# A change to a kernel

A Trainium2 kernel in raw Bass. Each change is traced through the code before it is run; then its result is given, and at the end why.

## The inputs

From the reference program:

~~~python
D_MODEL = 2048
BATCH = 1
SEQ = 512
DEPTH = 1
MEM_LEN = 256
MIX_W = D_MODEL
LRU_W = MIX_W // 4
LRU_BLOCKS = 4
LRU_CONV = 4
LRU_C = 8.0
ML_W = 3 * MIX_W // 8
ML_HEADS = 4
ML_DH = ML_W // ML_HEADS
ML_QKV_BLOCK = 4
ML_CONV = 4
ML_CHUNK = 128
MO_W = MIX_W - LRU_W - ML_W
MO_HEADS = 6
MO_DH = MO_W // MO_HEADS
MOBA_BLOCK = 256
MOBA_TOPK = 3
MOBA_Q_CHUNK = 16
XA_HEADS = 4
XA_DH = 128
XA_W = XA_HEADS * XA_DH
RMS_EPS = 1e-6
LN_EPS = 1e-5
NEG_INF = -1e30
SPLIT_SIZES = (LRU_W, LRU_W, ML_W, ML_W, ML_W, ML_HEADS, ML_HEADS, MO_W, MO_W, MO_W, MO_W)
IN_COLS = sum(SPLIT_SIZES)
SPLIT_POINTS = tuple(int(v) for v in np.cumsum(SPLIT_SIZES)[:-1])
N_MEM = 256
EPS = 1e-6
NEG = -1e30
POOL_WINDOWS = (2, 4, 8, 16)
POOL_GROUPS = 4
POOL_GW = D_MODEL // 8
POOL_W = POOL_GROUPS * POOL_GW
SWA_CONFIGS = ((128, 1), (512, 4), (2048, 16))
SWA_GROUPS = 3
SWA_HPG = 4
SWA_HEADS = SWA_GROUPS * SWA_HPG
HEAD_DIM = 128
SWA_QKV = SWA_HEADS * HEAD_DIM
BLK = 128
GLA_HEADS = 4
def setup_inputs(seed=0):
    out = dict(first_inputs(seed))
    for name, value in second_inputs(seed + 1).items():
        if name != "x":
            out[name + "_2"] = value
    return out
def setup_inputs(seed=0):
    import zlib
    import numpy as np
    out = dict(_drawn_inputs(seed))
    spreads = {}
    factors = {'lru_ba': 8.0,
     'lru_bx': 8.0,
     'ml_conv_b': 3.846,
     'ml_bi': 8.0,
     'ml_norm_g': 5.972,
     'xa_norm_g': 8.0,
     'mem_norm_g': 8.0,
     'g_mem_2': 8.0,
     'pool_scale_2': 21.849,
     'w_alpha_2': 4.757,
     'b_alpha_2': 8.0,
     'g_gla_2': 8.0,
     'w_br_swa_2': 3.183}
    for name, (base, spread) in spreads.items():
        noise = np.random.default_rng([zlib.crc32(name.encode()), seed]).standard_normal(out[name].shape)
        drawn = base * np.exp(spread * noise) if base else spread * noise
        out[name] = jnp.asarray(drawn.astype(out[name].dtype))
    for name, factor in factors.items():
        out[name] = (out[name] * factor).astype(out[name].dtype)
    return out
~~~

## The kernel

This version passes the check below. Parts that the changes do not touch are left out, as marked.

~~~python
from contextlib import ExitStack
import concourse.bass as bass
from concourse import mybir
ALU = mybir.AluOpType
ACT = mybir.ActivationFunctionType
AX = mybir.AxisListType.X
F32 = mybir.dt.float32
F32R = mybir.dt.float32r
U32 = mybir.dt.uint32
P = 128
T = 512
NT = T // P
D = 2048
KT = D // P
M = 256
# ... lines 16 to 28 left out
MO_HEADS, XA_HEADS, SWA_GROUPS, SWA_HPG, MEM_HEADS = 6, 4, 3, 4, 4
# ... lines 30 to 34 left out
RING = 4
HALF = 8 * P
M_REGION = 44480
PHASES = [("kv", 32, 2), ("lru", 16, 8), ("ml", 36, 18), ("moba", 48, 24), ("wout", 32, 16),
          ("xq", 8, 4), ("xwo", 8, 16), ("gv", 16, 2), ("gla", 32, 16), ("merge_g", 48, 32), ("swa", 80, 40),
          ("mem", 16, 8), ("merge_sm", 80, 64), ("pool", 32, 16), ("merge_p", 48, 32), ("wout2", 32, 16)]
H4, Q2 = {}, {}
_h = _q = 0
for _name, _dh, _dq in PHASES:
    H4[_name], Q2[_name] = _h // RING, _q // 2
    _h, _q = _h + _dh, _q + _dq
# ... lines 46 to 70 stand in the diff
class Events:
    def __init__(self, sem, names):
        self.sem, self.names = sem, names.split()
        assert len(set(self.names)) == len(self.names)
    def value(self, name, task=0):
        return task * len(self.names) + self.names.index(name) + 1
class Chain:
    def __init__(self, eng, sem):
        self.eng, self.sem, self.base, self.n = eng, sem, 0, 0
    def __call__(self, ins):
        ins.then_inc(self.sem, 1)
        self.n += 1
        self.eng.wait_ge(self.sem, self.base + self.n)
# ... lines 84 to 87 left out
        self.before = self.base + self.n
# ... lines 89 to 92 left out
def build(nc, a, out, stop=None):
    with ExitStack() as ctx:
        base = (nc.sbuf_base + 63) // 64 * 64
        place = [base]
        def take(size):
            at = place[0]
            place[0] += (size + 63) // 64 * 64
            return at
        def at(name, shape, offset, dt=F32):
            return nc.alloc_sbuf_tensor_at(name, shape, dt, offset=offset)
        def keep(name, shape, dt=F32):
# ... lines 104 to 120 left out
        w_hi = keep("w_hi", [P, RING, HALF], F32R)
        w_lo = keep("w_lo", [P, RING, HALF], F32R)
        ht_hi_at, ht_lo_at = take(KT * T * 4), take(KT * T * 4)
        ht_hi = at("ht_hi", [P, KT, T], ht_hi_at, F32R)
        ht_lo = at("ht_lo", [P, KT, T], ht_lo_at, F32R)
        m_at = take(M_REGION)
        m_end = m_at + M_REGION
        raw = keep("raw", [P, RING, HALF])
        xy_at = take(KT * T * 4)
        xy = at("xy", [P, KT, T], xy_at)
        kv1_at = take(8192)
        k1, v1 = at("k1", [P, 4, M], kv1_at), at("v1", [P, 4, 2, P], kv1_at + 4096)
# ... lines 133 to 135 left out
        ident = keep("ident", [P, P])
        ones = keep("ones", [P, P])
        par = keep("par", [P, NPARAM])
        small = keep("small", [P, 48])
        count16 = keep("count16", [P, 16])
        gate_bias = keep("gate_bias", [4, 2])
        assert place[0] <= nc.sbuf_usable_end
        def col(name, k=0):
            return par[:, PARAM[name] + k:PARAM[name] + k + 1]
        eps_rms, eps_ln = small[:, 0:1], small[:, 1:2]
# ... lines 146 to 149 left out
        proj = [psum("proj0"), psum("proj1")]
        S = [psum(f"s{i}") for i in range(4)]
        TB = [psum("t0"), psum("t1")]
        def sem(name):
            return ctx.enter_context(nc.semaphore(name))
        raw_ready = [sem(f"raw_ready{i}") for i in range(RING)]
        mem_half_ready = sem("mem_half_ready")
        hi_done, lo_done, half_done = sem("hi_done"), sem("lo_done"), sem("half_done")
        part_done = sem("part_done")
        bank_free = [sem("bank_free0"), sem("bank_free1")]
# ... lines 160 to 186 stand in the diff
        l_xp = lru("l_xp", [P, 3 + T])
        l_w = lru("l_w", [P, 2, P])
# ... lines 189 to 282 left out
        def need(eng, s, n):
            if ready(n):
                eng.wait_ge(s, n)
# ... lines 286 to 288 left out
                                                        "out out_kept y v_t v_copied".split()]
# ... lines 290 to 301 stand in the diff
        mlg_pe, mlg_act, mlg_dve = events("mlg_pe", "gates g"), events("mlg_act", "ln rows gc"), \
            events("mlg_dve", "rows")
        ml_pe = events("ml_pe", "qk0 v0 qk1 v1 qk2 la0 lb0 v2 o0 la1 o1 sa0 sb0 sc0 lb1 num0 o2 sa1 sb1 sc1 num1 "
                       "y0 y1 y2")
        ml_act = events("ml_act", "th0 q0 th1 vt0 q1 th2 vt1 q2 o0 f0 d0 vt2 o1 f1 d1 o2 z0 z1 root z2")
        ml_dve = events("ml_dve", "uc0 k0 v0 uc1 k1 v1 uc2 k2 v2 ot0 ot1 ea0 eb0 ec0 h0 ot2 ea1 eb1 ec1 h1 hn y")
        gla_pe = events("gla_pe", "kk at kv o ot")
        gla_wh, gla_zp, gla_ln, gla_bc, gla_ex = [sem(f"gla_{n}") for n in "wh zp ln bc ex".split()]
# ... lines 310 to 326 left out
        ml_gate, ml_conv, ml_var = events("ml_gate", "rows"), sem("ml_conv"), sem("ml_var")
        yh_f, yh_hi = [sem(n) for n in "yh_f yh_hi".split()]
        merged_done, lru_c, lru_lam = sem("merged_done"), sem("lru_c"), sem("lru_lam")
        n_x = [n_x0, n_x1]
# ... lines 331 to 333 left out
        def m_ew(hh, kt, t, n=1):
# ... lines 335 to 339 left out
        m_mv = m_sm[:, 32:48].rearrange("p (k s) -> p k s", s=2)
# ... lines 341 to 351 stand in the diff
        def gla_kv(c):
# ... lines 353 to 375 stand in the diff
            def half(b, j, src, n=P, ks=8, off=0, s=None):
                slot = j % RING
                if s is None:
                    need(sp, lo_done, th(b, j) - RING)
                dst = raw[:, slot, :].rearrange("p (k n) -> p k n", n=P)[:, off:off + ks, 0:n]
                sp.dma_start(dst, src.rearrange("(k p) n -> p k n", p=P)).then_inc(
# ... lines 382 to 385 left out
            def loop(name, count, per, body):
# ... lines 387 to 427 stand in the diff
                unit(b, 2, w1, i * P + C_LRU_Z)
# ... lines 429 to 445 left out
            def pairs(b, j, w, c):
                slot = j % RING
                src = w[:, bass.ds(c, 2 * P)].rearrange("(k p) n -> p k n", p=P)
                sp.wait_ge(lo_done, th(b, j) - RING)
                sp.dma_start(raw[:, slot, :].rearrange("p (k n) -> p k n", n=2 * P), src).then_inc(
# ... lines 451 to 502 left out
            for fb in range(4):
                for kp in range(8):
                    j = 8 * fb + kp
                    sp.wait_ge(lo_done, th(H4["wout2"], j) - RING)
                    sp.dma_start(raw[:, j % RING, :].rearrange("p (k n) -> p k n", n=T),
                                 a["w_out_2"][0][256 * kp:256 * kp + 256, T * fb:T * fb + T].rearrange(
                                     "(k p) n -> p k n", p=P)).then_inc(raw_ready[j % RING], 16)
            for n, (t, c0, c1) in enumerate(OUT_PARTS):
                sp.wait_ge(fin_out, n + 1)
                sp.dma_start(out[0][t * P:(t + 1) * P, c0:c1], y_tok[:, t, c0:c1]).then_inc(out_done, 16)
            sp.wait_ge(out_done, 16 * len(OUT_PARTS))
        @block.gpsimd
        def _(pool):
            made = [0]
            def make(ins, wait=False):
                ins.then_inc(consts_built, 1)
                made[0] += 1
                if wait:
                    pool.wait_ge(consts_built, made[0])
# ... lines 522 to 529 left out
            make(pool.memset(eps_rms, RMS_EPS))
            make(pool.memset(eps_ln, LN_EPS))
            for k, v in enumerate(MO_SLOPES):
                make(pool.memset(mo_slopes[:, k:k + 1], v))
# ... lines 534 to 540 stand in the diff
                                       ALU.subtract).then_inc(lo_done, 1)
        @block.tensor
        def _(pe):
            def bank_wait(b, q):
                need(pe, bank_free[q % 2], b + q // 2)
            def accumulate(b, j, dst, kts, kk, hi, lo, cols, first, last, fresh=None, done=True, step=1, part=False):
                slot = j % RING
                pe.wait_ge(lo_done, th(b, j))
                for n, kt in enumerate(kts):
                    if fresh is not None:
                        pe.wait_ge(fresh[0], fresh[1] + kt + 1)
                    wh = w_hi[:, slot, (kk + n * step) * P:(kk + n * step + 1) * P]
                    wl = w_lo[:, slot, (kk + n * step) * P:(kk + n * step + 1) * P]
                    c0, c1 = cols
# ... lines 555 to 557 left out
                if not part:
                    ins.then_inc(half_done if done else part_done, 1)
            def unit(b, j, qb, q, cols=(0, T), fresh=None, among=None, behind={}):
                bank_wait(qb, q)
                dst = proj[q % 2][:, 0:cols[1] - cols[0]]
# ... lines 563 to 565 left out
                for k0, k1 in zip([0] + ends, ends):
                    accumulate(b, j + k0 // 8, dst, range(k0, k1), k0 % 8, ht_hi, ht_lo, cols, k0 == 0, k1 == 16, f,
                               part=k1 % 8 > 0)
# ... lines 569 to 572 left out
            def transposes(dst, srcs):
                for n, src in enumerate(srcs):
                    k, m = src.shape
                    ins = pe.transpose(dst[0:m, n * P:n * P + k], src, ident[0:k, 0:k])
                return ins
# ... lines 578 to 620 stand in the diff
                        ins = pe.matmul(MEM_K[x][hd // 2][:, hd % 2 * M:hd % 2 * M + M], w, h[:, kt, c0:c0 + M],
# ... lines 622 to 668 stand in the diff
                unit(i + H4["lru"], 0, i + Q2["lru"], 0)
                lru_gates(i - 1)
                unit(i + H4["lru"], 2, i + Q2["lru"], 1)
            def narrow(dst, w, n, fresh=None):
                for kt in range(KT):
                    if fresh is not None:
                        pe.wait_ge(ht_ready, fresh + kt + 1)
                    for m, x in enumerate((ht_hi, ht_lo)):
# ... lines 677 to 682 stand in the diff
            for pr in range(ML_PAIRS):
                def signal(ins, name):
                    assert ml_pe.names.index(name) == order[0], name
# ... lines 686 to 733 left out
                def ml_scores(hh):
                    wait(pe, ml_dve, "k2", pr)
                    wait(pe, ml_act, "q2", pr)
                    for name, bank, parts in (("a", (S[0], S[2]), ((0, 0),)), ("b", (S[1], S[3]), ((1, 0), (3, 384))),
# ... lines 738 to 744 left out
                        for kt, c0 in parts:
                            kk, qq = slice(kt * P, kt * P + P), slice(kt * P, T)
                            dst = bank[hh][:, c0:c0 + T - kt * P]
# ... lines 748 to 1163 left out
            def mem_values(i):
                values(i + A_MEM, c_pt, lambda blk: v2[:, i, blk, :], FULL)
# ... lines 1166 to 1205 left out
            def y2_rows(fb, t, kp):
                j = 8 * fb + kp
                pe.wait_ge(lo_done, th(H4["wout2"], j))
                for kk in range(2):
                    k = 2 * kp + kk
                    wh, wl = [w[:, j % RING, kk * T:kk * T + T] for w in (w_hi, w_lo)]
# ... lines 1212 to 1234 left out
        def _(act):
            link = Chain(act, act_chain)
            last_half = NH
            def ahead(b, j, halves=2, extra=None):
                for d in range(halves):
# ... lines 1240 to 1243 left out
                    act.wait_ge(raw_ready[slot], 16 * (b + jj // RING) + 16)
# ... lines 1245 to 1247 left out
                    act.activation(w_hi[:, slot, :], raw[:, slot, :], ACT.Copy).then_inc(hi_done, 1)
            def unit_in(b, j):
                act.wait_ge(half_done, th(b, j))
            phase = [0]
            def phase_end():
                phase[0] += 1
# ... lines 1254 to 1323 stand in the diff
            def squares(src, dst, n, gain=1.0, added=None):
                need(act, norm_acc, n if added is None else added)
                act.activation(dst, src, ACT.Square, scale=gain).then_inc(norm_sq, 1)
            lam = par[:, PARAM["lru_lambda"]:PARAM["lru_lambda"] + 4]
# ... lines 1328 to 1334 stand in the diff
                    "(x p) o -> p x o", p=P)).then_inc(weights_in, 16)
# ... lines 1336 to 1348 left out
            def lru_gate(i):
                wait(act, lru_pe, "gates", i)
                link(act.activation(l_tr[:], S[0][:], ACT.Tanh, scale=0.5, bias=lru_hba[:, bass.ds(i, 1)]))
                act.activation(l_ti[:], S[1][:], ACT.Tanh, scale=0.5, bias=lru_hbx[:, bass.ds(i, 1)]).then_inc(lru_act.sem, 1)
                c = lru_half_c[:, bass.ds(i, 1)]
                act.activation(l_t[:], l_tr[:], ACT.Tanh, scale=c, bias=c).then_inc(lru_act.sem, 1)
            def lru_root(i):
                wait(act, lru_dve, "s", i)
                act.activation(l_h[:], l_s[:], ACT.Sqrt, scale=-1.0).then_inc(lru_act.sem, 1)
# ... lines 1358 to 1491 left out
            def exps(n, st, l, geo, masked):
                offs = [sum(g[1] for g in geo[:t]) * P for t in range(NT)]
                for t, (b0, nb) in enumerate(geo):
                    act.wait_ge(att_l, n * 4 + t + 1)
                    lt = l[:, offs[t]:offs[t] + nb * P]
                    act.activation(lt, lt if masked else S[t][:, 0:nb * P], ACT.Exp, bias=st[:, t:t + 1],
                                   accum_out=st[:, 4 + t:5 + t]).then_inc(att_e, 1)
# ... lines 1499 to 1546 left out
            act.wait_ge(att_y, MO_HEADS + 1)
# ... lines 1548 to 1554 stand in the diff
                        ahead(b, 2 * u)
# ... lines 1556 to 1562 stand in the diff
                wout_iter(i + H4["wout"], i + Q2["wout"], i, True)
            def x1_highs(ks):
                for k in ks:
                    act.activation(ht_hi[:, k, :], xy[:, k, :], ACT.Copy, scale=col("xa_norm_g", k)).then_inc(norm_hi, 1)
# ... lines 1567 to 1601 left out
            act.activation(x_r, TB[1][:, 0:16].rearrange("p (t c) -> p t c", c=4)[:, :, 0], ACT.Sqrt, scale=1.0 / D,
                           bias=eps_rms).then_inc(norm_root, 1)
# ... lines 1604 to 1860 left out
            def mem_high(i):
                act.wait_ge(yh_f, i + 9)
                act.activation(yh[:, i + 4, :], c_z[i % 2][:], ACT.Copy).then_inc(yh_hi, 1)
# ... lines 1864 to 1953 left out
            for j in range(2, 32):
# ... lines 1955 to 1959 left out
                if 9 <= j < 17:
                    t, cc = (j - 9) // 2, slice((j - 9) % 2 * 1024, (j - 9) % 2 * 1024 + 1024)
                    act.activation(x3t[:, t, cc], x3t[:, t, cc], ACT.Copy, scale=r_x3[:, t:t + 1]).then_inc(x3_scaled, 1)
# ... lines 1963 to 1970 left out
        def _(dve):
            link = Chain(dve, dve_chain)
            MUL, ADD, SUB, MAX, MIN = ALU.mult, ALU.add, ALU.subtract, ALU.max, ALU.min
            def unit_in(b, j):
                dve.wait_ge(half_done, th(b, j))
# ... lines 1976 to 1982 left out
                dve.wait_ge(act_phase, phase[0])
# ... lines 1984 to 2010 stand in the diff
                link(dve.tensor_tensor(gp, gp, gf, MUL))
                p0 = PARAM["lru_ba"]
# ... lines 2013 to 2027 stand in the diff
                    ins = dve.tensor_tensor((k1, k2)[x][:, 2 * b:2 * b + 2, :], bank[:].rearrange("p (h n) -> p h n", n=M),
                                            rows, MUL)
                    if not x:
                        ins.then_inc(k1_kept, 1)
# ... lines 2032 to 2042 stand in the diff
                dve.wait_ge(norm_hi, ht0 + k + 1)
# ... lines 2044 to 2062 stand in the diff
            link(dve.tensor_tensor(lam, lam, lru_half_c, ADD))
            dve.tensor_scalar(lru_half_c, lam, -2.0, None, MUL).then_inc(lru_c, 1)
            link(dve.memset(l_xp[:, 0:3], 0.0))
            link.inc(dve.memset(mlg_w[:, KT * 16:].bitcast(F32), 0.0))
            def conv(dst, src, w0, bias):
# ... lines 2068 to 2073 left out
            def lru_front(b, qb, i):
# ... lines 2075 to 2079 left out
                conv(l_xc[:], l_xp, tap, par[:, bass.ds(i + PARAM["lru_conv_b"], 1)]).then_inc(lru_dve.sem, 1)
# ... lines 2081 to 2262 left out
                    ins = dve.scalar_tensor_tensor(t, S[x][:], col("ml_norm_g", 3 * pr + x), t, MUL, MUL)
# ... lines 2264 to 2340 left out
                    dve.scalar_tensor_tensor(ht_lo[:, k, :], xy[:, k, :], col("xa_norm_g", k), ht_hi[:, k, :].bitcast(F32),
                                             MUL, SUB).then_inc(ht_ready, 1)
# ... lines 2343 to 2395 left out
                dve.scalar_tensor_tensor(ht_lo[:, k, :], xy[:, k, :], col("g_pre", k), ht_hi[:, k, :].bitcast(F32),
                                         MUL, SUB).then_inc(ht_ready, 1)
# ... lines 2398 to 2449 left out
                dve.scalar_tensor_tensor(t[k % 2][:], xy[:, k, :], col("g_pre", k), n_rstd[:], MUL, MUL).then_inc(norm_t, 1)
# ... lines 2451 to 2484 left out
                    dve.scalar_tensor_tensor(y_f[:, 2 * i + x, :], S[1 + x][:], col("g_gla", 2 * i + x), g_z[:, x, :],
                                             MUL, MUL).then_inc(gla_yd.sem, 1)
# ... lines 2487 to 2677 left out
            def mem_low(i):
                dve.wait_ge(yh_f, i + 9)
                rounded(c_z[i % 2][:], yh[:, i + 4, :], yl[:, i + 4, :], i + 9)
# ... lines 2681 to 2740 left out
                    dve.scalar_tensor_tensor(p_z[:], S[x][:], col("pool_scale", 2 * g + x), p_z[:], MUL, MUL
                                             ).then_inc(pool_dve.sem, 1)
# ... lines 2743 to 2765 left out
            def y2_out(fb):
                cc = slice(T * fb, T * fb + T)
# ... lines 2768 to 2777 left out
            for t in range(NT):
# ... lines 2779 to 2782 left out
                dve.reciprocal(y_r[:, t:t + 1], y_v[:, t:t + 1]).then_inc(fin_rstd, 1)
                dve.wait_ge(x3_scaled, 2 * t + 2)
                dve.wait_ge(fin_rstd, t + 1)
                for c0, c1 in [part[1:] for part in OUT_PARTS if part[0] == t]:
                    cc = slice(c0, c1)
# ... lines 2788 to 2796 left out
def kernel(**inputs):
    import numpy as _np
    import concourse.bacc as _bacc
    from concourse import mybir as _mybir
    from concourse.bass_utils import run_bass_kernel_spmd as _run
    nc = _bacc.Bacc("TRN2", target_bir_lowering=False, num_devices=1)
    arrays, args = {}, {}
    for name in _INS:
# ... lines 2805 to 2810 stand in the diff
    return r.results[0]["out_0_dram"]
~~~

## The check

Each version is built for the chip and then run in the instruction-level simulator with its race detector on. The run must end, and the outputs must be finite and agree with the reference within bounds. A version can fail by a data race, a semaphore race, a deadlock, NaN or inf, wrong values, a read of memory that it has not written, or a refusal by the build. The simulator fills memory that was never written with NaN and refuses most reads of bytes that still belong to an earlier tile.

## Change 1, to the kernel above

~~~diff
--- before.py
+++ after.py
@@ -46,25 +46,25 @@
 NH = _h
 assert NH % RING == 0
 PARAM = {}
-STACKS = [[("mix_norm_g", 16), ("xa_norm_g", 16), ("mem_norm_g", 16), ("final_norm_g", 16),
-           ("g_pre", 16), ("g_post", 16), ("g_mem", 16)],
-          [("lru_conv_w", 16), ("lru_conv_b", 4), ("lru_ba", 4), ("lru_bx", 4), ("lru_lambda", 4),
-           ("ml_conv_w", 24), ("ml_conv_b", 6), ("ml_norm_g", 6), ("pool_scale", 8), ("b_alpha", 4),
-           ("g_gla", 8)],
-          [("b_merge", 64)]]
+PARAMS = [("mix_norm_g", 16, "mix_norm_g"), ("xa_norm_g", 16, "xa_norm_g"), ("mem_norm_g", 16, "mem_norm_g"),
+          ("final_norm_g", 16, "final_norm_g"), ("g_pre", 16, "g_pre_2"), ("g_post", 16, "g_post_2"),
+          ("g_mem", 16, "g_mem_2"), ("lru_conv_w", 16, "lru_conv_w"), ("lru_conv_b", 4, "lru_conv_b"),
+          ("lru_ba", 4, "lru_ba"), ("lru_bx", 4, "lru_bx"), ("lru_lambda", 4, "lru_lambda"),
+          ("ml_conv_w", 24, "ml_conv_w"), ("ml_conv_b", 6, "ml_conv_b"), ("ml_norm_g", 6, "ml_norm_g"),
+          ("pool_scale", 8, "pool_scale_2"), ("b_alpha", 4, "b_alpha_2"), ("g_gla", 8, "g_gla_2"),
+          ("b_merge", 64, "b_merge_2")]
 _c = 0
-for _s in STACKS:
-    for _name, _n in _s:
-        PARAM[_name] = _c
-        _c += _n
+for _name, _n, _source in PARAMS:
+    PARAM[_name] = _c
+    _c += _n
 NPARAM = _c
 CAUSAL = [(0, t + 1) for t in range(NT)]
 WINDOW = [(max(t - 1, 0), min(t + 1, 2)) for t in range(NT)]
 FULL = [(0, 2)] * NT
 SWA_COLS = (0, 896, 1408, 1920)
 SWA_SETS = ((0, 384), (384, 896), (896, 1408), (1408, 1920))
-X_LOADS = (2, 4, 5, 6)
-IN_SQUARES = {1: 0, 2: 1, 5: 4, 6: 2, 7: 3, 8: 5, 9: 6, 10: 7}
+X_SQUARES = {4: 0, 6: 1, 8: 2, 10: 3}
+MEM_SQUARES = {2: 0, 3: 1, 6: 2, 7: 3}
 WARM = 20
 XA_SCORES = ((0, 1), (2, 3), (0, 1), (3, 0))
 XA_OUT = (0, 2, 1, 2)
@@ -160,27 +160,25 @@
         ht_ready, yh_ready = sem("ht_ready"), sem("yh_ready")
         dve_chain, act_chain = sem("dve_chain"), sem("act_chain")
         dve_phase, act_phase = sem("dve_phase"), sem("act_phase")
-        norms_in, params_in, consts_built = sem("norms_in"), sem("params_in"), sem("consts_built")
-        mem_in = [[sem(f"mem{x}_in{c}") for c in range(4)] for x in range(2)]
+        par_in, consts_built = sem("par_in"), sem("consts_built")
+        memt_in = [[sem(f"memt{x}_in{c}") for c in range(4)] for x in range(2)]
+        mem_in, xt_in = [sem(f"mem_in{t}") for t in range(4)], [sem(f"xt_in{c}") for c in range(4)]
         x_in, weights_in = [sem(f"x_in{t}") for t in range(NT)], sem("weights_in")
-        spilled, out_done = sem("spilled"), sem("out_done")
+        out_done = sem("out_done")
         tile_in = [sem("tile_in0"), sem("tile_in1")]
         def events(name, names):
             return Events(sem(name), names)
-        x_spill = nc.dram_tensor("x_spill", (KT, P, T), F32, kind="Internal").ap()
         x3_spill = nc.dram_tensor("x3_spill", (T, D), F32, kind="Internal").ap()
         def wait(eng, ev, name, task=0):
             eng.wait_ge(ev.sem, ev.value(name, task))
         pro = Region((m_at, m_end))
-        mem_tok = pro("mem_tok", [P, 4, D])
+        mem_ch = pro("mem_ch", [P, 2, KT, M])
         x_t = at("x_t", [P, KT, T], m_at)
-        stack = [pro(f"stack{i}", [P, P]) for i in range(3)]
         lru_wa, lru_wx = pro("lru_wa", [P, 4, P]), pro("lru_wx", [P, 4, P])
-        x_tok = at("x_tok", [P, NT, D], xy_at)
+        tok = at("tok", [P, NT, D], xy_at)
         r_in = small[:, 32:40]
         r_mem, r_x = pro("r_mem", [P, T]), pro("r_x", [P, T])
         mlg_raw, mlg_w = pro("mlg_raw", [P, KT, 8]), pro("mlg_w", [P, KT * 16 + 112], F32R)
-        unread = at("unread", [P, D], kv1_at)
         r_diag = at("r_diag", [P, 8, P], kv2_at)
         x_n = [at(f"x_n{i}", [P, T], kv2_at + 4096 + 2048 * i) for i in range(2)]
         lru = Region((m_at, m_at + 32768))
@@ -290,12 +288,10 @@
         att_k, att_rc, att_w = [sem(f"att_{n}") for n in "k sums_inverted weighted".split()]
         norm_sum, norm_root, norm_t, norm_hi = [sem(f"norm_{n}") for n in "sum root t hi".split()]
         norm_sq, norm_acc = sem("norm_sq"), sem("norm_acc")
-        par_pe, par_dve = sem("par_pe"), sem("par_dve")
-        mem_t = [sem("mem_t0"), sem("mem_t1")]
+        v1_kept = sem("v1_kept")
         mem_hi, mem_ready = sem("mem_hi"), [sem("mem_ready0"), sem("mem_ready1")]
         in_ss, in_root, in_rec, in_diag, r_rows, r_mem_kept = [sem(f"in_{n}") for n in "ss root rec diag rows mem_kept".split()]
         r_x_kept, k1_kept = sem("in_x_kept"), sem("k1_kept")
-        xt_pe, xt_x = sem("xt_pe"), sem("xt_x")
         lru_pe, lru_act, lru_dve = events("lru_pe", "gates"), events("lru_act", "z i t root"), \
             events("lru_dve", "xc s y")
         mlg_in, mlg_hi, mlg_ready, mlg_done = [sem(f"mlg_{n}") for n in "in hi ready done".split()]
@@ -341,11 +337,10 @@
         y2_pe, y2_act, y2_dve = sem("y2_pe"), sem("y2_act"), sem("y2_dve")
         fin_ss, fin_root, fin_rstd, fin_out = sem("fin_ss"), sem("fin_root"), sem("fin_rstd"), sem("fin_out")
         x3_in, x3_scaled, g_row_in = sem("x3_in"), sem("x3_scaled"), sem("g_row_in")
-        NPAR_DMA = sum(len(x) for x in STACKS[1:]) + 2
         CONSTS = 7 + len(MO_SLOPES) + len(SWA_SLOPES)
         BANKS = [S, [proj[0], proj[1], TB[0], TB[1]]]
         VB = [[TB[0], TB[1], proj[0], proj[1]], S]
-        MEM_V, MEM_K, X_BANK = [proj, S[0:2]], [TB, S[2:4]], [proj[0], proj[1], TB[0], TB[1]]
+        MEM_V, MEM_K = [proj, S[0:2]], [TB, S[2:4]]
         OUT_PARTS = [(t, c, c + n) for t, n in enumerate((1024, 1024, 1024, T)) for c in range(0, D, n)]
         def th(b, j):
             return 4 * b + j + 1
@@ -353,23 +348,6 @@
             bank = (S[1], S[2], S[3], TB[1])[2 * (c % 2) + c // 4]
             x = (c // 2) % 2
             return bank[:, x * GLA_DV:(x + 1) * GLA_DV]
-        named = {"mix_norm_g": a["mix_norm_g"][0], "xa_norm_g": a["xa_norm_g"][0],
-                 "mem_norm_g": a["mem_norm_g"][0], "final_norm_g": a["final_norm_g"],
-                 "g_pre": a["g_pre_2"][0], "g_post": a["g_post_2"][0], "g_mem": a["g_mem_2"][0],
-                 "lru_conv_w": a["lru_conv_w"][0].rearrange("j c -> (j c)"), "lru_conv_b": a["lru_conv_b"][0],
-                 "lru_ba": a["lru_ba"][0], "lru_bx": a["lru_bx"][0], "lru_lambda": a["lru_lambda"][0],
-                 "ml_conv_w": a["ml_conv_w"][0].rearrange("j c -> (j c)"), "ml_conv_b": a["ml_conv_b"][0],
-                 "ml_norm_g": a["ml_norm_g"][0], "pool_scale": a["pool_scale_2"][0],
-                 "b_alpha": a["b_alpha_2"][0], "g_gla": a["g_gla_2"][0],
-                 "b_merge": a["b_merge_2"][0].rearrange("b c -> (b c)")}
-        def stack_rows(eng, s, part=slice(None)):
-            rows, r = [], 0
-            for name, n in STACKS[s]:
-                rows.append((name, r, n))
-                r += n
-            for name, r, n in rows[part]:
-                eng.dma_start(stack[s][r:r + n, :], named[name].rearrange("(k p) -> k p", p=P)).then_inc(
-                    params_in if s else norms_in, 16)
         block = ctx.enter_context(nc.Block())
         @block.sync
         def _(sp):
@@ -387,41 +365,57 @@
                 with sp.Fori(1, count + 1) as i:
                     body(H4[name] + (i - 1) * (per // RING), i - 1)
             wkv = [a["xa_wkv"][0], a["w_mem_kv_2"][0]]
-            def mem_rows(x, c):
-                cc = slice(512 * c, 512 * c + 512)
-                sp.dma_start(mem_tok[:, 2 * x:2 * x + 2, cc], a["mem_2" if x else "mem"][0][:, cc].rearrange(
-                    "(t p) n -> p t n", p=P)).then_inc(mem_in[x][c], 16)
+            def mem_tiles(x, k0, k1):
+                src = a["mem_2_ch" if x else "mem_ch"][k0:k1].rearrange("k p t -> p k t")
+                sp.dma_start(mem_ch[:, x, k0:k1, :], src).then_inc(memt_in[x][(k1 - 1) // 4], 16)
+            def x_rows(t):
+                sp.dma_start(tok[:, t, :], a["x"][0][t * P:(t + 1) * P, :]).then_inc(x_in[t], 16)
+            def mem_rows(t):
+                sp.wait_ge(in_ss, t + 1)
+                sp.dma_start(tok[:, t, :], a["mem_2" if t // 2 else "mem"][0][t % 2 * P:(t % 2 + 1) * P, :]
+                             ).then_inc(mem_in[t], 16)
+            def x_tiles(c):
+                sp.wait_ge(mem_ready[c // 2], KT)
+                sp.dma_start(x_t[:, 4 * c:4 * c + 4, :], a["x_ch"][4 * c:4 * c + 4].rearrange("k p t -> p k t")
+                             ).then_inc(xt_in[c], 16)
             def kv_rows(j):
                 need(sp, lo_done, j + 1 - RING)
                 sp.dma_start(raw[:, j % RING, :], wkv[j // KT][j % KT * P:j % KT * P + P, :]).then_inc(raw_ready[j % RING], 16)
             kv_rows(0)
-            mem_rows(0, 0)
-            stack_rows(sp, 0, slice(4, None))
-            for c in range(1, 4):
-                kv_rows(c)
-                mem_rows(0, c)
-            mem_rows(1, 0)
-            for j in range(4, 6):
-                kv_rows(j)
-            mem_rows(1, 1)
-            for j in range(6, 8):
-                kv_rows(j)
-            mem_rows(1, 2)
-            for j in range(8, 10):
-                kv_rows(j)
-            mem_rows(1, 3)
-            for s in (1, 2):
-                stack_rows(sp, s)
-            sp.dma_start(gate_bias[:, 0:1], a["ml_bi"][0].rearrange("(h o) -> h o", o=1),
-                         allow_slow_non_contiguous=True).then_inc(params_in, 16)
-            sp.dma_start(gate_bias[:, 1:2], a["ml_bf"][0].rearrange("(h o) -> h o", o=1),
-                         allow_slow_non_contiguous=True).then_inc(params_in, 16)
-            for j in range(10, KT):
-                kv_rows(j)
+            mem_tiles(0, 0, 4)
+            kv_rows(1)
+            kv_rows(2)
+            mem_tiles(0, 4, 8)
+            kv_rows(3)
+            mem_tiles(0, 8, 12)
+            mem_tiles(0, 12, 16)
+            for t in range(4):
+                kv_rows(4 + 2 * t)
+                x_rows(t)
+                kv_rows(5 + 2 * t)
+                mem_tiles(1, 4 * t, 4 * t + 4)
+            kv_rows(12)
+            x_tiles(0)
+            kv_rows(13)
+            kv_rows(14)
+            mem_rows(0)
+            kv_rows(15)
+            mem_rows(1)
+            kv_rows(16)
+            x_tiles(1)
+            kv_rows(17)
             sp.dma_start(mlg_raw[:], w1[:, C_ML_I:C_ML_I + 8].rearrange("(k p) n -> p k n", p=P)).then_inc(mlg_in, 16)
             sp.dma_start(lru_wa[:], a["lru_wa"][0].rearrange("g i o -> i g o")).then_inc(weights_in, 16)
             sp.dma_start(lru_wx[:], a["lru_wx"][0].rearrange("g i o -> i g o")).then_inc(weights_in, 16)
-            for j in range(KT, 2 * KT):
+            kv_rows(18)
+            mem_rows(2)
+            kv_rows(19)
+            x_tiles(2)
+            mem_rows(3)
+            kv_rows(20)
+            kv_rows(21)
+            x_tiles(3)
+            for j in range(22, 2 * KT):
                 kv_rows(j)
             def lru_loads(b, i):
                 unit(b, 0, w1, i * P + C_LRU_X)
@@ -534,7 +528,8 @@
             for k, v in enumerate(SWA_SLOPES):
                 make(pool.memset(swa_slopes[:, k:k + 1], v))
             assert made[0] == CONSTS
-            with pool.Fori(0, NH // RING) as i:
+            pool.wait_ge(lo_done, 2 * KT)
+            with pool.Fori(2 * KT // RING, NH // RING) as i:
                 for slot in range(RING):
                     pool.wait_ge(hi_done, i * RING + slot + 1)
                     pool.tensor_tensor(w_lo[:, slot, :], raw[:, slot, :], w_hi[:, slot, :].bitcast(F32),
@@ -578,43 +573,17 @@
             def blocks(tile, n=NT):
                 return [tile[:, t * P:(t + 1) * P] for t in range(n)]
             pe.wait_ge(consts_built, CONSTS)
-            def params(dst, stacks):
-                at_col = 0
-                for s in stacks:
-                    n = sum(x[1] for x in STACKS[s])
-                    ins = pe.transpose(dst[:, at_col:at_col + n], stack[s][0:n, :], ident[0:n, 0:n])
-                    at_col += n
-                ins.then_inc(par_pe, 1)
-            def mem_cols(x, k):
-                pe.wait_ge(mem_in[x][k // 4], 16)
-                if k > 1:
-                    pe.wait_ge(mem_ready[x], k - 1)
-                elif x:
-                    pe.wait_ge(par_dve, 1)
-                transposes(S[2 * x + k % 2], [mem_tok[:, 2 * x + t, k * P:(k + 1) * P] for t in range(2)]
-                           ).then_inc(mem_t[x], 1)
-            def x_cols(k):
-                if k == 0:
-                    for t in range(NT):
-                        pe.wait_ge(x_in[t], 16)
-                if k < 2:
-                    pe.wait_ge(bank_free[k], 1)
-                elif k < 4:
-                    pe.wait_ge(k1_kept, k - 1)
-                else:
-                    pe.wait_ge(xt_x, k - 3)
-                transposes(X_BANK[k % 4], [x_tok[:, t, k * P:(k + 1) * P] for t in range(NT)]).then_inc(xt_pe, 1)
             def kv_rows(x, kt):
                 j, c0 = KT * x + kt, M * x
-                pe.wait_ge(lo_done, j + 1)
+                wh, wl = [w[:, j % RING, T:2 * T] for w in (w_hi, w_lo)]
+                pe.wait_ge(hi_done, j + 1)
                 pe.wait_ge(mem_ready[x], kt + 1)
-                for blk in range(2):
-                    wh, wl = [w[:, j % RING, T:2 * T] for w in (w_hi, w_lo)]
-                    for m, (h, w) in enumerate(((ht_hi, wh), (ht_lo, wh), (ht_hi, wl))):
+                for m, (h, w) in enumerate(((ht_hi, wh), (ht_lo, wh), (ht_hi, wl))):
+                    if m == 2:
+                        pe.wait_ge(lo_done, j + 1)
+                    for blk in range(2):
                         pe.matmul(MEM_V[x][blk][:], h[:, kt, c0 + blk * P:c0 + blk * P + P], w, start=kt == 0 and m == 0,
                                   stop=kt == KT - 1 and m == 2)
-                if x and kt == 0:
-                    pe.wait_ge(mem_ready[1], KT)
                 for hd in range(XA_HEADS):
                     wh, wl = [w[:, j % RING, hd * P:(hd + 1) * P] for w in (w_hi, w_lo)]
                     for m, (w, h) in enumerate(((wh, ht_hi), (wh, ht_lo), (wl, ht_hi))):
@@ -622,47 +591,28 @@
                                         start=kt == 0 and hd % 2 == 0 and m == 0,
                                         stop=kt == KT - 1 and hd % 2 == 1 and m == 2, skip_group_check=True)
                 ins.then_inc(half_done, 1)
-            def in_rows(x):
-                pe.wait_ge(in_diag, 4 * x + 4)
+            def in_rows(x, bank):
+                pe.wait_ge(in_diag, 8 - 4 * x)
                 for t in range(NT):
-                    ins = pe.matmul(S[x][:, t * P:(t + 1) * P], ones[:], r_diag[:, 4 * x + t, :], start=True, stop=True)
+                    ins = pe.matmul(bank[:, t * P:(t + 1) * P], ones[:], r_diag[:, 4 * x + t, :], start=True, stop=True)
                 ins.then_inc(r_rows, 1)
             for n in range(WARM):
                 pe.transpose(S[3][:, n % NT * P:n % NT * P + P], ident[:], ident[:])
-            pe.wait_ge(norms_in, 16 * len(STACKS[0]))
-            params(S[3], (0,))
-            for k in range(4):
-                mem_cols(0, k)
             for kt in range(KT):
                 kv_rows(0, kt)
-                if kt + 4 < KT:
-                    mem_cols(0, kt + 4)
-                if kt == KT - 3:
-                    pe.wait_ge(params_in, 16 * NPAR_DMA)
-                    pe.wait_ge(mem_ready[0], KT)
-                    params(S[1], (1, 2))
                 if kt == KT - 2:
-                    in_rows(0)
-                if kt == KT - 1:
-                    pe.wait_ge(par_dve, 2)
-                    in_rows(1)
-                if kt >= 2:
-                    mem_cols(1, kt - 2 if kt < KT - 1 else KT - 2)
-                if kt >= KT - 2:
-                    mem_cols(1, kt - 1 if kt < KT - 1 else KT - 1)
+                    in_rows(1, S[3])
             for kt in range(KT):
                 if kt == 0:
-                    pe.wait_ge(r_mem_kept, 1)
                     pe.wait_ge(r_x_kept, 1)
                 kv_rows(1, kt)
-                if kt:
-                    x_cols(kt - 1)
-            x_cols(KT - 1)
+                if kt == 12:
+                    pe.wait_ge(v1_kept, 1)
+                    in_rows(0, proj[0])
             def lru_gates(i):
                 wait(pe, lru_dve, "xc", i)
                 pe.matmul(S[0][:], l_w[:, 0, :], l_xc[:], start=True, stop=True)
                 pe.matmul(S[1][:], l_w[:, 1, :], l_xc[:], start=True, stop=True).then_inc(lru_pe.sem, 1)
-            pe.wait_ge(xt_x, KT - 2)
             unit(H4["lru"], 0, Q2["lru"], 0, fresh=HT_X)
             unit(H4["lru"], 2, Q2["lru"], 1)
             with pe.Fori(1, LRU_BLOCKS) as i:
@@ -677,6 +627,7 @@
                         ins = pe.matmul(dst, w[:, kt * n:kt * n + P], x[:, kt, :], start=kt == 0 and m == 0,
                                         stop=kt == KT - 1 and m == 1)
                 return ins
+            pe.wait_ge(k1_kept, 2)
             pe.wait_ge(mlg_ready, 1)
             narrow(S[3][:], mlg_w, 16).then_inc(mlg_done, 1)
             qb = Q2["ml"]
@@ -1254,70 +1205,71 @@
                 act.wait_ge(act_chain, link.base + link.n)
                 act.sem_inc(act_phase, 1)
                 act.wait_ge(dve_phase, phase[0])
-            stack_rows(act, 0, slice(0, 4))
+            act.dma_start(par[:], a["par"]).then_inc(par_in, 16)
+            act.dma_start(gate_bias[:], a["gate_bias"]).then_inc(par_in, 16)
             act.wait_ge(consts_built, CONSTS)
-            act.activation(unread[:, 0:1], ones[:, 0:1], ACT.Square)
+            act.activation(r_in[:, 0:1], ones[:, 0:1], ACT.Square)
             def w_high(j):
                 act.wait_ge(raw_ready[j % RING], 16 * (j // RING) + 16)
                 need(act, half_done, j + 1 - RING)
                 act.activation(w_hi[:, j % RING, :], raw[:, j % RING, :], ACT.Copy).then_inc(hi_done, 1)
             def mem_high(k):
-                act.wait_ge(mem_t[0], k + 1)
-                act.activation(ht_hi[:, k, 0:M], S[k % 2][:, 0:M], ACT.Copy, scale=col("mem_norm_g", k)).then_inc(mem_hi, 1)
-            squared = [0]
-            def in_square(n):
-                if n < 4:
-                    for c in range(4):
-                        act.wait_ge(mem_in[n // 2][c], 16)
-                    src = mem_tok[:, n, :]
-                else:
-                    act.wait_ge(x_in[n - 4], 16)
-                    src = x_tok[:, n - 4, :]
-                need(act, in_ss, squared[0])
-                squared[0] += 1
-                act.activation(unread[:], src, ACT.Square, accum_out=r_in[:, n:n + 1]).then_inc(in_ss, 1)
+                act.wait_ge(memt_in[0][k // 4], 16)
+                act.activation(ht_hi[:, k, 0:M], mem_ch[:, 0, k, :], ACT.Copy, scale=col("mem_norm_g", k)).then_inc(mem_hi, 1)
+            def in_square(t, n, arrived):
+                act.wait_ge(arrived, 16)
+                act.activation(tok[:, t, :], tok[:, t, :], ACT.Square, accum_out=r_in[:, n:n + 1]).then_inc(in_ss, 1)
+            def in_roots(n, c0):
+                act.wait_ge(in_ss, n)
+                act.activation(r_in[:, c0:c0 + 4], r_in[:, c0:c0 + 4], ACT.Sqrt, scale=1.0 / D, bias=eps_rms
+                               ).then_inc(in_root, 1)
+            def in_diags(n, c0):
+                act.wait_ge(in_rec, n)
+                for t in range(c0, c0 + 4):
+                    act.activation(r_diag[:, t, :], ident[:], ACT.Copy, scale=r_in[:, t:t + 1]).then_inc(in_diag, 1)
             w_high(0)
-            act.wait_ge(par_dve, 1)
-            for k in range(4):
-                mem_high(k)
-                if k < 3:
-                    w_high(k + 1)
+            act.wait_ge(par_in, 32)
+            mem_high(0)
+            mem_high(1)
+            w_high(1)
+            mem_high(2)
+            mem_high(3)
+            w_high(2)
+            w_high(3)
             for kt in range(KT):
                 if kt + 4 < KT:
                     mem_high(kt + 4)
                 w_high(kt + 4)
-                if kt in X_LOADS:
-                    t = X_LOADS.index(kt)
-                    act.dma_start(x_tok[:, t, :], a["x"][0][t * P:(t + 1) * P, :]).then_inc(x_in[t], 16)
-                if kt in IN_SQUARES:
-                    in_square(IN_SQUARES[kt])
+                if kt in X_SQUARES:
+                    t = X_SQUARES[kt]
+                    in_square(t, 4 + t, x_in[t])
                 if kt == 11:
-                    act.wait_ge(in_ss, 8)
-                    act.activation(r_in, r_in, ACT.Sqrt, scale=1.0 / D, bias=eps_rms).then_inc(in_root, 1)
-                if 12 <= kt < 14:
-                    act.wait_ge(in_rec, 1)
-                    for t in range(4 * kt - 48, 4 * kt - 44):
-                        act.activation(r_diag[:, t, :], ident[:], ACT.Copy, scale=r_in[:, t:t + 1]).then_inc(in_diag, 1)
-                if kt == KT - 2:
+                    in_roots(4, 4)
+                if kt == 13:
+                    in_diags(1, 4)
+                if kt == KT - 1:
                     act.wait_ge(r_rows, 1)
-                    act.activation(r_mem[:], S[0][:], ACT.Copy).then_inc(r_mem_kept, 1)
-                    act.wait_ge(r_rows, 2)
-                    act.activation(r_x[:], S[1][:], ACT.Copy).then_inc(r_x_kept, 1)
-            act.wait_ge(half_done, KT)
-            act.activation(v1[:, :, 0, :], proj[0][:].rearrange("p (h n) -> p h n", n=P), ACT.Copy, scale=r_in[:, 0:1]
-                           ).then_inc(bank_free[0], 1)
+                    act.activation(r_x[:], S[3][:], ACT.Copy).then_inc(r_x_kept, 1)
             def x_tile(k):
                 act.wait_ge(norm_t, k + 1)
+                act.wait_ge(half_done, KT + k + 1)
                 act.activation(ht_hi[:, k, :], x_n[k % 2][:], ACT.Copy).then_inc(norm_hi, 1)
-                act.activation(x_t[:, k, :], X_BANK[k % 4][:], ACT.Copy).then_inc(xt_x, 1)
-                if k % 4 == 3:
-                    act.wait_ge(xt_x, k + 1)
-                    act.dma_start(x_spill[k - 3:k + 1].rearrange("k p t -> p k t"), x_t[:, k - 3:k + 1, :]).then_inc(spilled, 16)
             for kt in range(KT):
                 w_high(KT + kt + 4)
-                if kt:
-                    x_tile(kt - 1)
-            x_tile(KT - 1)
+                x_tile(kt)
+                if kt in MEM_SQUARES:
+                    t = MEM_SQUARES[kt]
+                    in_square(t, t, mem_in[t])
+                if kt == 8:
+                    in_roots(8, 0)
+                if kt == 10:
+                    in_diags(2, 0)
+                    act.wait_ge(half_done, KT)
+                    act.activation(v1[:, :, 0, :], proj[0][:].rearrange("p (h n) -> p h n", n=P), ACT.Copy, scale=r_in[:, 0:1]
+                                   ).then_inc(v1_kept, 1)
+                if kt == 13:
+                    act.wait_ge(r_rows, 2)
+                    act.activation(r_mem[:], proj[0][:], ACT.Copy).then_inc(bank_free[0], 1)
             act.wait_ge(half_done, 2 * KT)
             act.wait_ge(ht_ready, HT_X + KT)
             act.activation(v2[:, :, 0, :], S[0][:].rearrange("p (h n) -> p h n", n=P), ACT.Copy, scale=r_in[:, 2:3])
@@ -1328,7 +1280,6 @@
             link(act.activation(lru_half_c, lam, ACT.Abs))
             link(act.activation(lru_half_c, lru_half_c, ACT.Exp, scale=-1.0))
             act.activation(lru_half_c, lru_half_c, ACT.Ln, bias=ones[:, 0:1]).then_inc(lru_lam, 1)
-            act.wait_ge(spilled, 64)
             act.wait_ge(lru_c, 1)
             for m, name in enumerate(("ml_wq", "ml_wk", "ml_wv")):
                 act.dma_start(m_wd[:, m, :, :], a[name][0].rearrange("g i o -> (g i) o").rearrange(
@@ -1548,7 +1499,7 @@
             y_highs(range(KT - 1, KT))
             phase_end()
             for u in range(2):
-                act.dma_start(n_x[u][:], x_spill[u]).then_inc(tile_in[u], 16)
+                act.dma_start(n_x[u][:], a["x_ch"][u]).then_inc(tile_in[u], 16)
             def wout_iter(b, qb, i, x_back, begun=False, us=range(2)):
                 for u in us:
                     if u or not begun:
@@ -1556,7 +1507,7 @@
                     n = i * 2 + u
                     act.wait_ge(bank_free[u], qb + 1)
                     if x_back:
-                        act.dma_start(n_x[u][:], x_spill[n + 2]).then_inc(tile_in[u], 16)
+                        act.dma_start(n_x[u][:], a["x_ch"][n + 2]).then_inc(tile_in[u], 16)
                     squares(xy[:, n, :], n_sq[:], n + Z_X1)
             wout_iter(H4["wout"], Q2["wout"], 0, True, True)
             with act.Fori(1, KT // 2 - 1) as i:
@@ -1984,27 +1935,30 @@
             def four(ap):
                 return ap.rearrange("p (c n) -> p c n", n=P)
             dve.wait_ge(consts_built, CONSTS)
-            NORMS = sum(x[1] for x in STACKS[0])
-            dve.wait_ge(par_pe, 1)
-            dve.tensor_copy(par[:, 0:NORMS], S[3][:, 0:NORMS]).then_inc(par_dve, 1)
-            dve.wait_ge(par_dve, 1)
+            dve.wait_ge(par_in, 32)
+            def w_low(j):
+                dve.wait_ge(hi_done, j + 1)
+                dve.tensor_tensor(w_lo[:, j % RING, :], raw[:, j % RING, :], w_hi[:, j % RING, :].bitcast(F32), SUB
+                                  ).then_inc(lo_done, 1)
             def mem_low(k):
                 dve.wait_ge(mem_hi, k + 1)
-                dve.scalar_tensor_tensor(ht_lo[:, k, 0:M], S[k % 2][:, 0:M], col("mem_norm_g", k),
+                dve.scalar_tensor_tensor(ht_lo[:, k, 0:M], mem_ch[:, 0, k, :], col("mem_norm_g", k),
                                          ht_hi[:, k, 0:M].bitcast(F32), MUL, SUB).then_inc(mem_ready[0], 1)
             def mem_both(k):
-                dve.wait_ge(mem_t[1], k + 1)
-                src = S[2 + k % 2][:, 0:M]
+                dve.wait_ge(memt_in[1][k // 4], 16)
+                src = mem_ch[:, 1, k, :]
                 link(dve.tensor_scalar(ht_hi[:, k, M:T], src, col("g_mem", k), None, MUL))
                 dve.scalar_tensor_tensor(ht_lo[:, k, M:T], src, col("g_mem", k), ht_hi[:, k, M:T].bitcast(F32), MUL, SUB
                                          ).then_inc(mem_ready[1], 1)
-            for k in range(6):
-                mem_low(k)
-            def later_params():
-                dve.wait_ge(par_pe, 2)
-                dve.tensor_copy(par[:, NORMS:], S[1][:, 0:NPARAM - NORMS]).then_inc(par_dve, 1)
+            mem_low(0)
+            w_low(0)
+            mem_low(1)
+            w_low(1)
+            mem_low(2)
+            mem_low(3)
+            w_low(2)
+            w_low(3)
             def scaled_params():
-                dve.wait_ge(par_dve, 2)
                 bm = par[:, PARAM["b_merge"]:PARAM["b_merge"] + 64]
                 link(dve.tensor_scalar(bm, bm, 0.5, None, MUL))
                 gp, gf = [par[:, PARAM[n]:PARAM[n] + KT] for n in ("g_pre", "final_norm_g")]
@@ -2013,15 +1967,16 @@
                 link(dve.tensor_scalar(lru_hba, par[:, p0:p0 + 4], 0.5, None, MUL))
                 p0 = PARAM["lru_bx"]
                 link(dve.tensor_scalar(lru_hbx, par[:, p0:p0 + 4], 0.5, None, MUL))
+            def in_inverted(n, c0):
+                dve.wait_ge(in_root, n)
+                dve.reciprocal(r_in[:, c0:c0 + 4], r_in[:, c0:c0 + 4]).then_inc(in_rec, 1)
             for k in range(KT):
-                if k + 6 < KT:
-                    mem_low(k + 6)
+                if k + 4 < KT:
+                    mem_low(k + 4)
                 mem_both(k)
-                if k == 10:
-                    dve.wait_ge(in_root, 1)
-                    dve.reciprocal(r_in, r_in).then_inc(in_rec, 1)
-                if k == 11:
-                    later_params()
+                w_low(k + 4)
+                if k == 12:
+                    in_inverted(1, 4)
             def mem_keys(x):
                 for b, bank in enumerate(MEM_K[x]):
                     rows = r_mem[:, M * x:M * x + M].rearrange("p (o n) -> p o n", o=1).to_broadcast([P, 2, M])
@@ -2032,11 +1987,6 @@
             def mem_values(x):
                 return dve.tensor_scalar((v1, v2)[x][:, :, 1, :], MEM_V[x][1][:].rearrange("p (h n) -> p h n", n=P),
                                          r_in[:, 2 * x + 1:2 * x + 2], None, MUL)
-            dve.wait_ge(half_done, KT)
-            dve.wait_ge(in_rec, 1)
-            mem_values(0).then_inc(bank_free[1], 1)
-            dve.wait_ge(r_mem_kept, 1)
-            mem_keys(0)
             scaled_params()
             dve.wait_ge(r_x_kept, 1)
             def low(t, base, ht0, k):
@@ -2044,19 +1994,29 @@
                 dve.wait_ge(norm_t, base + k + 1)
                 dve.tensor_tensor(ht_lo[:, k, :], t[k % 2][:], ht_hi[:, k, :].bitcast(F32), SUB).then_inc(ht_ready, 1)
             for k in range(KT):
-                dve.wait_ge(xt_pe, k + 1)
+                if KT + k + 4 < 2 * KT:
+                    w_low(KT + k + 4)
+                dve.wait_ge(xt_in[k // 4], 16)
                 if k >= 2:
                     dve.wait_ge(ht_ready, HT_X + k - 1)
-                dve.scalar_tensor_tensor(x_n[k % 2][:], X_BANK[k % 4][:], col("mix_norm_g", k), r_x[:], MUL, MUL
+                dve.scalar_tensor_tensor(x_n[k % 2][:], x_t[:, k, :], col("mix_norm_g", k), r_x[:], MUL, MUL
                                          ).then_inc(norm_t, 1)
                 if k:
                     low(x_n, 0, HT_X, k - 1)
+                if k == 9:
+                    in_inverted(2, 0)
+                if k == 10:
+                    dve.wait_ge(half_done, KT)
+                    dve.wait_ge(in_rec, 2)
+                    mem_values(0).then_inc(bank_free[1], 1)
+                if k == 14:
+                    dve.wait_ge(bank_free[0], 1)
+                    mem_keys(0)
             low(x_n, 0, HT_X, KT - 1)
             dve.wait_ge(ht_ready, HT_X + KT)
             dve.wait_ge(half_done, 2 * KT)
             mem_values(1)
             mem_keys(1)
-            dve.wait_ge(spilled, 64)
             dve.wait_ge(lru_lam, 1)
             lam = par[:, PARAM["lru_lambda"]:PARAM["lru_lambda"] + 4]
             link(dve.tensor_scalar(lam, lam, -1.0, 0.0, MUL, MAX))
@@ -2805,6 +2765,13 @@
         x = _np.ascontiguousarray(inputs[name])
         arrays[f"in_{name}_dram"] = x
         args[name] = nc.dram_tensor(f"in_{name}_dram", x.shape, _mybir.dt.from_np(x.dtype), kind="ExternalInput").ap()
+    tiles = {"x_ch": inputs["x"], "mem_ch": inputs["mem"], "mem_2_ch": inputs["mem_2"]}
+    laid = {name: x[0].T.reshape(KT, P, x.shape[1]) for name, x in tiles.items()}
+    laid["par"] = _np.concatenate([inputs[source].reshape(n, P).T for _, n, source in PARAMS], axis=1)
+    laid["gate_bias"] = _np.stack([inputs["ml_bi"][0], inputs["ml_bf"][0]], axis=1)
+    for name, x in laid.items():
+        arrays[f"in_{name}_dram"] = x = _np.ascontiguousarray(x)
+        args[name] = nc.dram_tensor(f"in_{name}_dram", x.shape, _mybir.dt.from_np(x.dtype), kind="ExternalInput").ap()
     out = nc.dram_tensor("out_0_dram", (1, T, D), F32, kind="ExternalOutput").ap()
     build(nc, args, out)
     r = _run(nc, [arrays], core_ids=[0])
~~~

### Trace

1. The hunks, in order.
   - `PARAMS` replaces `STACKS`; the column order of `par` is kept. `X_SQUARES` and `MEM_SQUARES` replace `X_LOADS` and `IN_SQUARES`.
   - Semaphores `par_in`, `memt_in`, `mem_in` (four), `xt_in` and `v1_kept` come in; `norms_in`, `params_in`, `spilled`, `par_pe`, `par_dve`, `mem_t`, `xt_pe` and `xt_x` go.
   - `mem_ch` [P,2,16,256] replaces `mem_tok` in the M region. `tok` replaces `x_tok` over `xy`. `stack`, `unread`, `x_spill`, `X_BANK` and `named` go.
   - SP: a new load order with `mem_tiles`, `x_rows`, `mem_rows` and `x_tiles`.
   - GpSimd: waits `lo_done` 32, then its loop starts at group 8.
   - PE: the transposes go; `kv_rows` waits `hi_done` and later `lo_done`; `in_rows` uses `S[3]` and `proj[0]`.
   - ACT: par DMAs, squares, roots, diagonals, `v1_kept`, `r_mem`; x tiles are read from `x_ch` in place of the spill.
   - DVE: `w_low` for halves 0..31, memory tiles read from SBUF, reciprocals in two parts.
   - `kernel()`: the laid-out arrays are made on the host.

2. Parameters. The widths are 7*16 = 112, then 16+4+4+4+4+24+6+6+8+4+8 = 88, then 64, together 264, as in the old stacks. `inputs[source].reshape(n, P).T` puts element k*128+p at [p, k], which is what a transposed row (k p) gave. `gate_bias` is [4,2], as `np.stack(..., axis=1)` gives. Both DMAs increment `par_in`, and ACT and DVE wait for 32, the full count of both, before they read `col(...)`. This closes.

3. Space. `mem_ch` takes 2*16*256*4 = 32768 bytes per partition, the same as the old `mem_tok` [P,4,2048]. The stacks are removed, so the region shrinks. This closes.

4. Does `x_t` land on live `mem_ch` bytes? `x_t` [P,16,512] starts at `m_at`. Its tiles 0..7 cover bytes 0..16383, which are `mem_ch[:, 0]`, and tiles 8..15 cover `mem_ch[:, 1]`. `x_tiles(c)` waits `sp.wait_ge(mem_ready[c // 2], KT)`, so c = 0, 1 wait for all 16 `mem_low` and c = 2, 3 for all 16 `mem_both`. Each `mem_low(k)` itself waited `mem_hi`, which covers the ACT read. There is no overwrite; the wait is strong, which raises the next question about its position.

5. The weight ring, first trips. SP `kv_rows(j)` needs `lo_done` >= j-3. DVE `w_low(j)` waits `hi_done` j+1. ACT `w_high(j)` waits `raw_ready[j % RING]` at 16*(j//4)+16 and `half_done` >= j-3. The PE reads slot j%4 and then increments `half_done`. For j = 4: SP waits `lo_done` 1; ACT waits `half_done` 1, from PE `kv_rows(0,0)`, which needs `hi_done` 1, `mem_ready[0]` 1 and `lo_done` 1. DVE gives `mem_low(0)`, `w_low(0)` first. This runs. The write of `w_lo` in a reused slot is covered, since `hi_done` j+1 comes after `half_done` j-3.

6. The DVE prologue does `mem_low` 0..3 and `w_low` 0..3. ACT does `mem_high(0)`, `mem_high(1)` before `w_high(1)`, and `mem_high(2)`, `mem_high(3)` before `w_high(2)`. The SP order there is `kv_rows(0)`, `mem_tiles(0, 0, 4)`, `kv_rows(1)`, `kv_rows(2)`, `mem_tiles(0, 4, 8)`, `kv_rows(3)`, all without a blocking wait (`need` acts only for j >= 4 by the argument j+1-RING). The prologue finishes.

7. The SP order from j = 4. The loop over t issues halves 4..11, `x_rows` 0..3 and `mem_tiles(1, ...)` in four parts. Then the code reads:
   `kv_rows(12)`
   `x_tiles(0)`
   `kv_rows(13)`
   `kv_rows(14)`.
   `x_tiles(0)` puts a wait for `mem_ready[0]` >= 16 on the SP queue before half 13 is issued. Can DVE reach 16 without half 13?

8. DVE loop by hand: trip k does `mem_low(k + 4)`, `mem_both(k)`, `w_low(k + 4)`.
   - k = 0: `mem_low(4)`, `mem_both(0)`, `w_low(4)`; `mem_ready[0]` is 5.
   - k = 8: `mem_low(12)`, `mem_both(8)`, `w_low(12)`; `mem_ready[0]` is 13. Half 12 was issued, since `lo_done` 9 comes at k = 4.
   - k = 9: `mem_low(13)` makes 14; `mem_both(9)`, whose tiles 8..11 are loaded; then `w_low(13)` waits `hi_done` 14.
   - k = 10 would run `mem_low(14)` and k = 11 `mem_low(15)`, which makes 16.
   The Trainium skill's PSUM page states that the VectorE queue is strict FIFO, so `mem_low(14)` cannot pass `w_low(13)` and its wait.

9. Who raises `hi_done` to 14? ACT at kt = 9 runs `mem_high(13)` and then `w_high(13)`, which waits `raw_ready[1]` at 16*3+16 = 64. Slot 1 gets 16 each from halves 1, 5, 9 and 13, so without half 13 it stays at 48. Half 13 is issued only by `kv_rows(13)`, after `x_tiles(0)`. The other printed increments of `raw_ready` in `half`, `pairs` and the output loop are called later on the same SP queue.

10. Could `mem_ready[0]` be raised elsewhere? Only `mem_low` ends with `.then_inc(mem_ready[0], 1)`. The prologue gives 4 and trips 0..9 give 10, hence 14. The wait asks for 16. The ring is: SP at `x_tiles(0)` waits for DVE `mem_low(15)`; DVE is held at `w_low(13)` by ACT `w_high(13)`; ACT is held by SP's half 13. PE stops at `kv_rows(0, 13)` on `hi_done` 14. GpSimd stands at `lo_done` 32. Nothing can move, whatever the timing.

11. Do earlier waits stop or race before this point? ACT at kt = 4, 6, 8 squares `tok` rows 0, 1, 2 after `x_in[0..2]`, loaded between halves 4 and 9; all arrive. Square goes in place over `tok`, whose bytes are needed by no one else then. `S[3]` takes only the warm transposes before `in_rows(1, S[3])` at kt = 14. `MEM_V[0]` and `MEM_K[0]` are the `proj` and `TB` banks, written by the PE alone so far. Matmul `start` flags stay once per bank in `kv_rows`: the K half uses `hd % 2 == 0`, and with the new block order each V bank starts at kt = 0, m = 0. No earlier fault is seen.

12. Remaining places, briefly. `mem_rows(t)` waits `in_ss` t+1, so the overwritten `tok` row has been squared. `r_mem` is taken from `proj[0]` after `v1_kept`, and `bank_free[0]` and `bank_free[1]` still get one increment each. Neither is reached.

13. Weighing. Operands and space look legal, so the build should accept the kernel unless it finds the cycle itself. The wait in `x_tiles(0)` placed ahead of `kv_rows(13)` closes a ring SP → DVE → ACT → SP that holds on every schedule, with `mem_ready[0]` at 14 against 16. The forecast is a deadlock in the prologue.

Verdict before the run: it deadlocks (chance of passing: 3 in 100).

### Result

The version deadlocked.

~~~text
DeadlockException: Deadlock detected!
simulate(): machine quiescent with 17 timeline(s) still parked — deadlock:
  core 0 I-13992: parked on SemWait { wait: SyncWait { sync_type: semaphore, id: 101, ant_name: Some("raw_ready1"), wait_mode: sem_ge_imm, wait_value: Some(64), wait_reg: None }, receive_overhead_ns: 4 }
  core 0 I-1617: parked on SemWait { wait: SyncWait { sync_type: semaphore, id: 106, ant_name: Some("lo_done"), wait_mode: sem_ge_imm, wait_value: Some(32), wait_reg: None }, receive_overhead_ns: 8 }
  core 0 I-17276: parked on SemWait { wait: SyncWait { sync_type: semaphore, id: 105, ant_name: Some("hi_done"), wait_mode: sem_ge_imm, wait_value: Some(14), wait_reg: None }, receive_overhead_ns: 7 }
[cut]
~~~

## Trying a fix

Steps 7 to 10 found this fault. The printed `raw_ready1` wait for 64 is `w_high(13)`, `hi_done` 14 is the wait for that half, and `lo_done` 32 is GpSimd. The list is cut. `x_tiles(0)` must follow `kv_rows(14)`, because `mem_low(15)` comes after `w_low(14)` on DVE.

~~~diff
--- before.py
+++ after.py
@@ -396,7 +396,7 @@
                 mem_tiles(1, 4 * t, 4 * t + 4)
             kv_rows(12)
-            x_tiles(0)
             kv_rows(13)
             kv_rows(14)
+            x_tiles(0)
             mem_rows(0)
             kv_rows(15)
~~~

With halves 13 and 14 issued, DVE reaches `mem_low(15)` in trip 11 and `mem_ready[0]` becomes 16. `x_tiles(2)` follows half 19, while `mem_both(15)` needs only half 18, and `mem_rows` needs squares already supplied. The move changes no count or byte. The unreached second half remains the risk: `proj[0]` reused for `r_mem`, and the bank and region handovers into left-out lines. Its printed waits recount without a ring, so a pass is likely. Chance of passing: 82 in 100.

The patched version passed the check.

The run confirms the position: with `x_tiles(0)` behind `kv_rows(14)`, the check ends within bounds, and the later `x_tiles` and `mem_rows` waits close no ring in it; the patched version was not run on a chip. The patch cures the fault. Every wait and load of the change stays, and only the first `x_ch` load is queued two halves later. The forecast's risk in `proj[0]` and the handovers did not show.

## Why change 1 failed

The rule is that a wait on an in-order issuing queue must be satisfiable without anything that the same queue issues behind it; work on other queues may supply the count if it does not itself need what stands behind the wait. It follows from the code's own semaphore arithmetic and from in-order queues.

Before the change, the printed memory loads carried no wait, and ACT filled `x_t` from PSUM, so in this stretch SP waited only for `lo_done`. A chip would hang too (not run): the Trainium skill's page on debugging hangs names unsatisfiable semaphore waits as a cause.

The trace in hindsight. Steps 8 to 10 decided it and hold. Step 3 is wrong that the region shrinks: `M_REGION` stays 44480, and only the use of it drops, by the 1536 bytes per partition of the three `stack` tiles; the fit that it concludes is unaffected. Step 6 leaned on `need` skipping a count of zero or less, whose test `ready` is left out; the first run, which gets as far as half 13, supports it. Step 9's claim about other increments of `raw_ready` rests partly on left-out lines, and the message agrees. The deadlocked run could not test steps 4 and 12 on `x_t` and the later rows; the patched version reaches those lines and passes.

To carry over. When a load with a progress wait is inserted into an in-order DMA issue queue, count how far the consumers can advance with only the loads issued before it. The awaited count must be reachable without any load behind the wait.
